# A change to a kernel

A Trainium2 kernel in Tile. Each change is traced through the code before it is run; then its result is given, and at the end why.

## The inputs

From the reference program:

~~~python
D_MODEL = 1024
BATCH = 1
SEQ = 1024
DEPTH = 1
DEC_BATCH = 8
DEC_SEQ = 1
PAST_LEN = 2048
PAGE_SIZE = 128
RW_HEADS = 8
RW_HEAD_DIM = 64
RW_WIDTH = RW_HEADS * RW_HEAD_DIM
DECAY_LORA = 64
ICLR_LORA = 64
GATE_LORA = 128
RW_COLS = 3 * RW_WIDTH + DECAY_LORA + ICLR_LORA + GATE_LORA
GN_EPS = 64e-5
MLA_HEADS = 8
QK_NOPE = 64
QK_ROPE = 32
V_HEAD = 64
Q_LORA = 384
KV_LORA = 256
MLA_COLS = Q_LORA + KV_LORA + QK_ROPE
ROPE_THETA = 10000.0
Q_BLOCK = 128
ATTN_SCALE = (QK_NOPE + QK_ROPE) ** -0.5
IN_COLS = RW_COLS + MLA_COLS + 2 * D_MODEL
N_EXPERTS = 64
TOP_K = 8
N_GROUPS = 8
TOPK_GROUPS = 4
EXPERT_FF = 256
SHARED_FF = 256
ROUTED_SCALE = 2.5
MOE_BLOCK = 128
DN_ALPHA = (2 * DEPTH) ** 0.25
DN_BETA = (8 * DEPTH) ** -0.25
LN_EPS = 1e-5
RMS_EPS = 1e-6
kernel_name = 'hybrid_rwkv7_mla_moe_decode_step'
~~~

The reference program's inputs, by name, type and shape:

~~~text
x_prompt: float32 [1, 1024, 1024]
x_sample: float32 [8, 1, 1024]
c_prompt: float32 [1, 1024]
c_sample: float32 [8, 1024]
cache_ckv: float32 [1, 160, 128, 256]
cache_krope: float32 [1, 160, 128, 32]
state_wkv: float32 [1, 8, 8, 64, 64]
state_shift: float32 [1, 8, 1792]
page_table: int32 [8, 16]
w_ada: float32 [1, 1024, 6144]
b_ada: float32 [1, 6144]
w_in: float32 [1, 1024, 4512]
mu_shift: float32 [1, 1792]
w_decay0: float32 [1, 512]
w_decay_up: float32 [1, 64, 512]
a0: float32 [1, 512]
w_iclr_up: float32 [1, 64, 512]
w_gate_up: float32 [1, 128, 512]
k_k: float32 [1, 512]
k_a: float32 [1, 512]
r_k: float32 [1, 512]
lnx_g: float32 [1, 512]
lnx_b: float32 [1, 512]
w_branch_a: float32 [1, 512, 1024]
g_qnorm: float32 [1, 384]
w_uq: float32 [1, 384, 768]
g_kvnorm: float32 [1, 256]
w_uk: float32 [1, 256, 512]
w_uv: float32 [1, 256, 512]
w_branch_b: float32 [1, 512, 1024]
w_out: float32 [1, 1024, 1024]
ln1_g: float32 [1, 1024]
ln1_b: float32 [1, 1024]
w_router: float32 [1, 1024, 64]
b_router: float32 [1, 64]
w_exp_gate: float32 [1, 64, 1024, 256]
w_exp_up: float32 [1, 64, 1024, 256]
w_exp_down: float32 [1, 64, 256, 1024]
w_sh_gate: float32 [1, 1024, 256]
w_sh_up: float32 [1, 1024, 256]
w_sh_down: float32 [1, 256, 1024]
ln2_g: float32 [1, 1024]
ln2_b: float32 [1, 1024]
~~~

## The kernel

This version passes the check below. Parts that the changes do not touch are left out, as marked.

~~~python
import math
from contextlib import ExitStack, nullcontext
import numpy as np
import concourse.bass as bass
import concourse.tile as tile
from concourse import mybir
F32 = mybir.dt.float32
F32R = mybir.dt.float32r
BF = mybir.dt.bfloat16
I32 = mybir.dt.int32
U32 = mybir.dt.uint32
AF = mybir.ActivationFunctionType
OP = mybir.AluOpType
AX = mybir.AxisListType
PSUM = bass.MemoryType.PSUM
DRAM = bass.MemoryType.DRAM
NT = 1032
NP = 1024
CH = [(0, 344), (344, 344), (688, 344)]
SH = [(0, 384), (384, 384), (768, 264)]
# ... lines 21 to 24 left out
def layout_constants():
# ... lines 26 to 28 left out
    parts = {}
# ... lines 30 to 34 left out
    sel = np.zeros((128, 4, 8))
    for i in range(4):
        sel[p, i, 2 * i + p // 64] = 1
    parts['sel8'] = sel.reshape(128, 32)
# ... lines 39 to 46 left out
    parts['rep32'] = (p[:, None] % 32 == j[None, :] % 32)
# ... lines 48 to 55 left out
    parts['pq'] = (p // 32)[:, None]
# ... lines 57 to 75 left out
STRIDE = 1160
NROW = NT + 128
# ... lines 78 to 88 left out
NB = dict(w=384, egu=NU, ewd=EWD, ed=ED, ep=EP, ey=EY, xt=XT, xg=XG)
FC = 768
FO = 8, 0, 1, 2, 3, 4, 5, 6, 7
NB1 = dict(w=128, egu=2, ewd=2, ed=2, ep=2, ey=1, xt=1, xg=1)
# ... lines 93 to 107 left out
    def tile(self, *a, tag=None, **kw):
        return (self.own if tag in self.tags else self.rest).tile(*a, tag=tag, **kw)
class Kern:
    def __init__(self, ctx, tc, I, O, dbg=None):
        self.ctx, self.tc, self.nc, self.I, self.O = ctx, tc, tc.nc, I, O
        self.dbg = dbg or (lambda *a: None)
        self.ident_n = 0
    def pool(self, name, bufs=1, space=None):
        if space is None:
            return self.ctx.enter_context(self.tc.tile_pool(name=name, bufs=bufs))
        return self.ctx.enter_context(self.tc.tile_pool(name=name, bufs=bufs, space=space))
    def c(self, name):
        late, o, w = COFF[name]
        return self.CN[late][:, o:o + w]
# ... lines 122 to 129 left out
        self.bk = {k: ctx.enter_context(self.tc.tile_pool(name='ps' + k, bufs=v, space=PSUM, reuse_waits='tile'))
                   for k, v in n.items()}
    def ps(self, name, use='mm'):
        return self.bk[use].tile([128, 512], F32, tag=use, name=name)
    def ps2(self, name):
        return self.bk['rw'].tile([128, 2, 512], F32, tag='rw', name=name)
    def tr(self, out, in_, n=None):
        k = in_.shape[0]
        b = in_.base_partition() if hasattr(in_, 'base_partition') else 0
        self.nc.tensor.transpose(out, in_, self.ident[b:b + k, b:b + k])
# ... lines 140 to 151 left out
    def vecs(self, pool):
        nc, I = self.nc, self.I
        rows = pool.tile([48, 128], F32, name='vrows')
        self.voff = {}
        o = 0
        for nm, n in (('mu_shift', 14), ('w_decay0', 4), ('a0', 4), ('k_k', 4), ('k_a', 4), ('r_k', 4),
                      ('lnx_g', 4), ('lnx_b', 4), ('g_qnorm', 3), ('g_kvnorm', 2)):
            nc.gpsimd.dma_start(rows[o:o + n, :], I[nm].rearrange("o (m p) -> (o m) p", p=128))
# ... lines 160 to 162 left out
        ps = self.ps('psv')
        self.tr(ps[:, 0:o], rows[:o, :])
        nc.vector.tensor_copy(self.VT[:, :o], ps[:, 0:o])
        self.omka = self.cp.tile([128, 4], F32, name='omka')
        nc.vector.tensor_scalar(self.omka, self.v('k_a', 0, 4), -1.0, 1.0, op0=OP.mult, op1=OP.add)
# ... lines 168 to 174 left out
        nc, I = self.nc, self.I
# ... lines 176 to 181 left out
        ps = self.ps('psc').rearrange("p (k t) -> p k t", t=64)
# ... lines 183 to 189 left out
        nc, I = self.nc, self.I
# ... lines 191 to 199 left out
    def ada_bias(self, g, pool):
# ... lines 201 to 205 left out
        for q in range(4):
            if (g * 4 + q) // 2 in (1, 4):
                s = self.badd[32 * q:32 * q + 32, :]
                nc.gpsimd.tensor_scalar(s, s, 1.0, None, op0=OP.add)
# ... lines 210 to 224 left out
        nc, I = self.nc, self.I
# ... lines 226 to 245 left out
    def make_h(self, pool):
        nc, I = self.nc, self.I
# ... lines 248 to 256 left out
        for half in range(2):
            for k in range(8):
                x = self.xT[half][:, k]
                cs = slice(half * 512, half * 512 + 512)
                nc.scalar.activation(self.hh[:, k, cs], x, AF.Identity, bias=sh(k), scale=sc(k))
                if k % 2:
                    nc.gpsimd.tensor_scalar(x, x, sc(k), sh(k), op0=OP.mult, op1=OP.add)
                else:
                    nc.vector.tensor_scalar(x, x, sc(k), sh(k), op0=OP.mult, op1=OP.add)
# ... lines 266 to 272 left out
        nc, I, pool = self.nc, self.I, self.wp
# ... lines 274 to 302 left out
    def mix(self, p, i, pool, out=None):
# ... lines 304 to 309 left out
        if out is None:
            nc.vector.scalar_tensor_tensor(p, d, self.v('mu_shift', i), p, op0=OP.mult, op1=OP.add)
        else:
            o1, o2 = out
            nc.vector.scalar_tensor_tensor(o1, d[:, :NP].rearrange("p (c t) -> p c t", t=64), self.v('mu_shift', i),
                                           p[:, :NP].rearrange("p (c t) -> p c t", t=64), op0=OP.mult, op1=OP.add)
            nc.vector.scalar_tensor_tensor(o2, d[:, NP:], self.v('mu_shift', i), p[:, NP:], op0=OP.mult, op1=OP.add)
    def shift_state(self, pool):
        nc, I = self.nc, self.I
        ss = pool.tile([8, 1792], F32, tag='ss', name='ss', bufs=1)
        nc.scalar.dma_start(ss, I['state_shift'][0])
        ps = self.ps('psss').rearrange("p (k t) -> p k t", t=32)
# ... lines 322 to 337 left out
    def stage_b(self, pool):
        nc, I = self.nc, self.I
        P = lambda nm: pool.tile([128, NT], F32, tag='p', name='p' + nm, bufs=7)
# ... lines 341 to 356 left out
        K = []
        sqs = []
        for i in range(4):
            p = self.win([(512 + i * 128, 128)], f'k{i}', P(f'k{i}'))
# ... lines 361 to 366 left out
        for c0, n in CH:
# ... lines 368 to 371 left out
            nc.vector.tensor_scalar(nin[:, c0:c0 + n], ps[0:8, :n], 1e-12, None, op0=OP.add)
        nc.scalar.activation(nin, nin, AF.Sqrt)
        nc.vector.reciprocal(nin, nin)
        xwa = self.win([(1536, 128)], 'xwa', P('xwa'))
        self.mix(xwa, 12, pool)
        nc.scalar.activation(xwa[0:64, :], xwa[0:64, :], AF.Tanh)
        xg = self.win([(1664, 128)], 'xg', P('xg'))
# ... lines 379 to 383 left out
        for i in range(4):
            r = self.win([(i * 128, 128)], f'r{i}', P(f'r{i}'))
            vv = self.win([(1024 + i * 128, 128)], f'v{i}', P(f'v{i}'))
# ... lines 387 to 402 left out
            nc.vector.tensor_tensor_scan(s1[:, :NP], rmask, s1[:, :NP], 0.0, op0=OP.mult, op1=OP.add)
# ... lines 404 to 415 left out
            nc.vector.tensor_scalar(km, a, self.v('k_a', i), self.omka[:, i:i + 1], op0=OP.mult, op1=OP.add)
# ... lines 417 to 434 left out
            nc.gpsimd.tensor_scalar(bv, bv, self.v('lnx_b', i), None, op0=OP.add)
# ... lines 436 to 450 left out
    def mla_norm(self, tl, nm, pool, parts=None):
        nc = self.nc
        for c0, n in CH:
            s = slice(c0, c0 + n)
# ... lines 455 to 474 left out
    def rw_gram(self, i, avr, bk, pool):
        nc = self.nc
        GB = pool.tile([128, 16, 2, 3, 64], F32, tag='G', name=f'G{i}', bufs=2)
        for p in range(4):
            ps = self.ps2('psg')
            for j in range(8):
                c, hh = j // 2, j % 2
                r, x = slice(hh * 64, hh * 64 + 64), p * 4 + c
# ... lines 483 to 495 left out
    def rw_trans(self, i, avr, bk, GB, pool):
        nc = self.nc
        AX = pool.tile([128, 16, 3, 64], F32, tag='AX', name=f'AX{i}', bufs=2)
        for p in range(4):
            x = slice(p * 4, p * 4 + 4)
# ... lines 501 to 546 left out
        ps = self.ps2('psy')
# ... lines 548 to 556 left out
        ps = self.ps2('psp')
# ... lines 558 to 579 left out
    def rw_mq(self, i, avr, pool):
        MQ = pool.tile([128, 16, 2, 64], F32, tag='MQ', name=f'MQ{i}', bufs=2)
        for hh in range(2):
            r = slice(hh * 64, hh * 64 + 64)
# ... lines 584 to 586 left out
    def rw_wu(self, i, GB, AX, T, MQ, pool):
        nc = self.nc
        for p in range(4):
            xs = slice(p * 4, p * 4 + 4)
            ps = self.ps2('psw')
            for c in range(4):
                for hh in range(2):
                    r = slice(hh * 64, hh * 64 + 64)
                    nc.tensor.matmul(ps[r, hh, c * 128:(c + 1) * 128], T[r, p * 4 + c, :],
                                     AX[r, p * 4 + c, hh:hh + 2, :].rearrange("p a b -> p (a b)"), start=True, stop=True)
            for hh in range(2):
                r = slice(hh * 64, hh * 64 + 64)
                nc.scalar.activation(AX[r, xs, hh:hh + 2, :], ps[r, hh].rearrange("p (x a b) -> p x a b", x=4, a=2), AF.Copy)
            ps = self.ps2('psm')
            for c in range(4):
                for hh in range(2):
                    r = slice(hh * 64, hh * 64 + 64)
                    nc.tensor.matmul(ps[r, hh, c * 128:(c + 1) * 128], AX[r, p * 4 + c, 1, :],
                                     GB[r, p * 4 + c, hh, 0:2, :].rearrange("p a b -> p (a b)"), start=True, stop=True)
            for hh in range(2):
                r = slice(hh * 64, hh * 64 + 64)
                m = MQ[r, xs].rearrange("p x a k -> p (x a k)")
                nc.vector.tensor_add(m, m, ps[r, hh])
    def rw_chain(self, i, GB, AX, MQ, pool):
        nc = self.nc
        O = pool.tile([128, 2, 512], F32, tag='OT', name=f'O{i}', bufs=1)
        half = lambda hh: slice(hh * 64, hh * 64 + 64)
        part = lambda ps, rows, hh: ps[half(rows)].rearrange("t (p h v) -> t h p v", p=4, h=2)[:, hh]
# ... lines 615 to 625 left out
        ps = free(0)
        for c in range(4):
# ... lines 628 to 632 left out
            for hh in range(2):
                r = half(hh)
                nc.vector.tensor_tensor(new[r, :, hh, :], part(ps, hh, hh),
                                        self.gL[r, :, i * 4 + c, None].to_broadcast([64, 4, 64]), op=OP.mult)
            for hh in range(2):
                nc.scalar.activation(O[half(c % 2), c // 2].rearrange("t (p h v) -> t h p v", p=4, h=2)[:, hh],
                                     part(ps, 1 - hh, hh), AF.Copy)
# ... lines 640 to 642 left out
        with self.tc.issue_after(nc.sync.dma_start(self.OD[i * 256:(i + 1) * 256].rearrange("(u p) n -> p u n", u=2), O).ins):
            self.zero_some(7)
    def rw_center(self, src, dst, ss, pool):
        V = self.nc.vector
# ... lines 647 to 649 left out
        V.tensor_reduce(m[:n], v3(src), axis=AX.X, op=OP.add)
        V.tensor_scalar(m[:n], m[:n], -1.0 / 64, None, op0=OP.mult)
        V.tensor_tensor(v3(dst), v3(src), m[:n, :, None].to_broadcast([n, 8, 64]), op=OP.add)
        sq = pool.tile([128, 512], F32, tag='osq', name='osq', bufs=1)
        self.nc.scalar.activation(sq[:n], dst[:n], AF.Square)
        V.tensor_reduce(ss, v3(sq), axis=AX.X, op=OP.add)
    def rw_state(self, pool):
        nc = self.nc
        St = pool.tile([128, 4, 64], F32, tag='om2', name='Sf', bufs=1)
        for hh in range(2):
            r = slice(hh * 64, hh * 64 + 64)
            nc.gpsimd.tensor_copy(St[r], self.rwS[0][r, :, hh, :])
        ps = self.ps2('psst')[:, 0]
# ... lines 663 to 707 left out
    def rw_sample_load(self, pool):
        nc, I = self.nc, self.I
        rows = pool.tile([32, 5, 128], F32, tag='srow', name='srow', bufs=1)
        sD = self.sD = self.dr.tile([4, 2, 5, 8, 64], F32, name='sD')
        for g, n in ((0, 4), (4, 1)):
# ... lines 713 to 715 left out
            nc.scalar.activation(rows[:, g:g + n, :].rearrange("p a b -> p (a b)"), ps[0:32, :n * 128], AF.Copy)
        for hp in range(4):
            for e in range(2):
                nc.sync.dma_start(sD[hp, e].rearrange("j b k -> b j k"), rows[hp * 8:hp * 8 + 8, :, e * 64:e * 64 + 64])
# ... lines 720 to 724 left out
    def rw_sample(self, hp, pool):
        nc, I = self.nc, self.I
        oS, sa = self.soS, self.ssa
        bc = lambda t: t[:, :, None].to_broadcast([128, 8, 64])
        S = pool.tile([128, 8, 64], F32, tag='sS', name='sS', bufs=2)
        V = pool.tile([128, 5, 8, 64], F32, tag='svb', name='svb', bufs=2)
# ... lines 731 to 736 left out
        nc.vector.tensor_reduce(sa[:, hp], tmp, axis=AX.X, op=OP.add)
# ... lines 738 to 745 left out
        nc.vector.tensor_reduce(oS[:, hp, :], tmp, axis=AX.X, op=OP.add)
# ... lines 747 to 757 left out
        ps = self.ps('psos')
# ... lines 759 to 762 left out
    def rw_out(self, pool):
# ... lines 764 to 767 left out
        nc.vector.tensor_scalar(rs, self.oss, 1.0 / 64, 64e-5, op0=OP.mult, op1=OP.add)
# ... lines 769 to 771 left out
        for t in range(9):
# ... lines 773 to 784 left out
            if t % 4 == 3 or t == 8:
                c0 = t // 4 * 512
                w = min(512, NT - c0)
                s = slice(c0, c0 + w)
                for i in range(4):
# ... lines 790 to 793 left out
                    nc.vector.scalar_tensor_tensor(d, ps[:, :w], self.v('lnx_g', i), d, op0=OP.mult, op1=OP.add)
# ... lines 795 to 798 left out
        nc, I = self.nc, self.I
# ... lines 800 to 820 left out
    def mla_rope(self, X, pool):
        nc = self.nc
        for c0, n in CH:
            s = slice(c0, c0 + n)
# ... lines 825 to 840 left out
    def mla_q(self, hp, pool):
        nc = self.nc
        for c0, n in CH:
            s = slice(c0, c0 + n)
# ... lines 845 to 853 left out
    def mla_kr(self, pool):
# ... lines 855 to 857 left out
        for c0, n in CH:
            s = slice(c0, c0 + n)
# ... lines 860 to 872 left out
    def mla_rows(self, gs, pool):
        nc, O = self.nc, self.O
        for g in gs:
            n = 128 if g < 8 else 8
            s = slice(g * 128, g * 128 + n)
# ... lines 878 to 895 left out
            V = pool.tile([128, 512], F32, tag='V', name=f'V{t}', bufs=6)
# ... lines 897 to 899 left out
    def mla_kn(self, hp, kv, pool):
        nc = self.nc
        for c in range(2):
            s = slice(c * 512, c * 512 + 512)
# ... lines 904 to 912 left out
    def mla_scores(self, qt, qT, kT, rinv, pool):
# ... lines 914 to 925 left out
        st = pool.tile([128, 8], F32, tag='st', name='st', bufs=5)
        for j, (c0, n, ps) in enumerate(sc):
            nc.vector.tensor_reduce(st[:, j:j + 1], ps[:, :n], axis=AX.X, op=OP.max)
        if len(sc) == 2:
            nc.vector.tensor_tensor(st[:, 0:1], st[:, 0:1], st[:, 1:2], op=OP.max)
        nc.vector.tensor_scalar(st[:, 2:3], st[:, 0:1], -SCALE, None, op0=OP.mult)
        p = pool.tile([128, 1024], F32, tag='pr', name='pr', bufs=2)
        pT = pool.tile([128, 8, 128], F32, tag='pT', name='pT', bufs=PT)
        for j, (c0, n, ps) in enumerate(sc):
            nc.scalar.activation(p[:, c0:c0 + n], ps[:, :n], AF.Exp, bias=st[:, 2:3], scale=SCALE, accum_out=st[:, 4 + j:5 + j])
# ... lines 936 to 943 left out
        if len(sc) == 2:
            nc.vector.tensor_add(st[:, 4:5], st[:, 4:5], st[:, 5:6])
        nc.vector.reciprocal(rinv, st[:, 4:5])
# ... lines 947 to 953 left out
        ps = self.ps('pspv', 'at')
# ... lines 955 to 963 left out
        nc, I = self.nc, self.I
# ... lines 965 to 990 left out
    def mla_load(self, hp):
        nc = self.nc
        for e in range(2):
            h = 2 * hp + e
            q, k = self.qt[h % 4], self.kt[h % 4]
            r, a = slice(e * 64, e * 64 + 64), QUAD.index(h % 4) * 32
# ... lines 997 to 1003 left out
        V = pool.tile([128, 8, 128], F32, tag='V', name=f'Va{hp}', bufs=1)
# ... lines 1005 to 1012 left out
    def page_rows(self, pool):
        nc, I = self.nc, self.I
        idx = self.pidx = self.cp.tile([128, 2, 8], I32, name='pidx')
# ... lines 1016 to 1021 left out
        nc.vector.tensor_scalar(idf, idf, 16.0, self.c('p16'), op0=OP.mult, op1=OP.add)
        nc.vector.tensor_copy(idx, idf)
    def sample_queries(self, pool):
# ... lines 1025 to 1035 left out
        pq = [self.ps(f'psql{e}', 'mm') for e in range(2)]
        for hp in range(4):
            for e in range(2):
                r = slice(e * 64, e * 64 + 64)
                for ct in range(2):
                    o = (ct * 4 + hp) * 8
                    nc.tensor.matmul(pq[e][:, o:o + 8], ukT[r, hp, ct * 128:(ct + 1) * 128], self.qS[r, hp, :],
                                     start=True, stop=True)
        for e in range(2):
            for ct in range(2):
                nc.vector.tensor_copy(qlT[:, ct, :, e:8:2],
                                      pq[e][:, ct * 32:ct * 32 + 32].rearrange("p (h b) -> p b h", h=4))
# ... lines 1048 to 1050 left out
        for X in range(2):
# ... lines 1052 to 1054 left out
            nc.tensor.matmul(pr[:, X * 32:X * 32 + 32], self.c('rep32'), bd.rearrange("p a b -> p (a b)"),
# ... lines 1056 to 1060 left out
    def mla_sample(self, pool):
        nc, I = self.nc, self.I
# ... lines 1063 to 1084 left out
        def front(b):
# ... lines 1086 to 1112 left out
            R = [slice(32 * q, 32 * q + 32) for q in range(4)]
# ... lines 1114 to 1157 left out
        ps = self.ps('psml', 'at')
# ... lines 1159 to 1173 left out
        nc.vector.tensor_reduce(sm, ml[:, 1, :].rearrange("p (q h) -> p h q", q=4), axis=AX.X, op=OP.add)
# ... lines 1175 to 1177 left out
        ps = self.ps('pswt', 'at')
# ... lines 1179 to 1190 left out
        ps = self.ps('psol', 'at')
        for ct in range(2):
            for b in range(8):
                o = (ct * 8 + b) * 8
                nc.tensor.matmul(ps[:, o:o + 8], oP[:, b, ct * 128:(ct + 1) * 128], self.c('rep32')[:, 0:8], start=True, stop=True)
        nc.vector.tensor_add(olT.rearrange("p a b h -> p (a b h)"), olT.rearrange("p a b h -> p (a b h)"), ps[:, 0:128])
        ps = self.ps('psov', 'at')
# ... lines 1198 to 1203 left out
    def split(self, hi, lo, src, act=True):
# ... lines 1205 to 1209 left out
        self.last_split = nc.vector.tensor_sub(lo, src, hi.bitcast(F32))
# ... lines 1211 to 1213 left out
    def branch(self, wname, gate0, parts, chunks, pool, done):
        nc, I = self.nc, self.I
        W = {}
# ... lines 1217 to 1221 left out
        def one(m, c0, n):
            s = slice(c0, c0 + n)
# ... lines 1224 to 1236 left out
    def parts_of(self, chunks, rows):
        parts = {}
        for c0, n in chunks:
            parts[c0] = []
            for k in range(4):
                p = [self.op.tile([128, BC[0][1]], F32R, tag='p', name='op' + c, bufs=OP_)[:, :n] for c in 'hl']
                for f, src in rows(k):
# ... lines 1244 to 1251 left out
        parts = self.parts_of(BC, lambda k: [(0, self.OT[k])])
# ... lines 1253 to 1256 left out
        parts = self.parts_of(BC, lambda k: [(0, self.obT[:, k]), (NP, self.obS[:, k])])
# ... lines 1258 to 1271 left out
    def rows_bn(self, u, n, pool):
        nc = self.nc
        st = pool.tile([128, 2, 6], F32, tag='bst', name='bst', bufs=3)
        for j in range(2):
            nc.vector.bn_stats(st[:n, j, :], u[:n, j * 512:(j + 1) * 512])
        mv = pool.tile([128, 2], F32, tag='bmv', name='bmv', bufs=3)
        nc.vector.bn_aggr(mv[:n], st[:n].rearrange("p a b -> p (a b)"))
# ... lines 1279 to 1283 left out
    def tail_setup(self, pool):
        nc, I = self.nc, self.I
# ... lines 1286 to 1291 left out
        V = nc.vector
# ... lines 1293 to 1315 left out
        self.IT = self.lp.tile([128, 3], I32, name='IT')
        for j in range(3):
            nc.gpsimd.tensor_scalar(self.IT[:, j:j + 1], self.c('pidx'), float(SH[2][0] + 128 * j), None, op0=OP.add)
        self.selacc = self.lp.tile([128, 10, 64], BF, name='selacc')
        nc.vector.memset(self.selacc, 0.0)
    def route_setup(self, pool):
# ... lines 1322 to 1324 left out
        self.dest = pool.tile([128, 9, 8], I32, name='dest')
        self.ebase = pool.tile([128, 64], F32, name='ebase')
        nc.gpsimd.tensor_scalar(self.ebase, self.c('iota64'), float(STRIDE), 1.0, op0=OP.mult, op1=OP.add)
        self.pairs = pool.tile([128, 9, 8, 2], F32, name='pairs')
        for t in range(9):
            nc.gpsimd.tensor_scalar(self.pairs[:, t, :, 0], self.c('pidx').to_broadcast([128, 8]), float(t * 128), None, op0=OP.add)
    def moe_scratch(self, pool):
        nc = self.nc
        self.h2D = self.dr.tile([NROW, 1024], F32, name='h2D')
        self.accD = [self.dr.tile([NROW, 1024], F32, name=f'accD{j}') for j in range(2)]
# ... lines 1335 to 1339 left out
        self.zeros = [(self.h2D, NT)] + [(self.accD[0], r) for r in range(SH[2][0], NROW, 128)] + [(self.accD[1], r) for r in range(0, NROW, 128)]
        self.zero = z
        with self.tc.issue_after(self.h_done.ins):
# ... lines 1343 to 1348 left out
    def wout_weights(self, pool, rpool):
        nc, I = self.nc, self.I
        self.woh = [pool.tile([128, 1024], F32R, name=f'woh{k}') for k in range(8)]
        self.wol = [pool.tile([128, 1024], F32R, name=f'wol{k}') for k in range(8)]
        for k in range(8):
            for hf in range(2):
                s = slice(hf * 512, hf * 512 + 512)
# ... lines 1356 to 1359 left out
        V = self.nc.vector
# ... lines 1361 to 1373 left out
    def tail(self, t, pool):
        nc, I = self.nc, self.I
        n = 128 if t < 8 else 8
        r0 = t * 128
        md = self.md[t // 8]
        x = pool.tile([128, 1024], F32, tag='tx', name='tx', bufs=2)
        src = I['x_prompt'][0, r0:r0 + n, :] if t < 8 else I['x_sample'].rearrange("b o d -> (b o) d")
        nc.sync.dma_start(x[:n], src)
        mp = pool.tile([128, 2, 8, 128], F32, tag='tm', name='tm', bufs=2)
        for c0, w in BC:
            a, e = max(c0, r0), min(c0 + w, r0 + n)
            if a < e:
                nc.sync.dma_start(mp.rearrange("p j k t -> p (j k) t")[:, :, a - r0:e - r0],
                                  self.mD[c0].bitcast(F32).rearrange("j k p t -> p (j k) t")[:, :, a - c0:e - c0])
        u = pool.tile([128, 1024], F32, tag='tu', name='tu', bufs=2)
        for hf in range(2):
            s = slice(hf * 512, hf * 512 + 512)
# ... lines 1391 to 1395 left out
        nc.vector.scalar_tensor_tensor(u[:n], x[:n], ALPHA, u[:n], op0=OP.mult, op1=OP.add)
# ... lines 1397 to 1415 left out
        nc.sync.dma_start(self.h2D[r0:r0 + n, :], h[:n])
# ... lines 1417 to 1424 left out
    def route(self, t, n, hT, pool):
        nc = self.nc
        r0 = t * 128
        V = nc.vector
        ps = self.ps('psrt')
        for k in range(8):
            nc.tensor.matmul(ps[:n, :64], hT[:, k, :n], self.wr[:, k, :], start=(k == 0), stop=(k == 7))
        W = lambda nm, w, dt=F32, bufs=2: pool.tile([128, w], dt, tag='r' + nm, name='r' + nm, bufs=bufs)
        s = W('s', 64)
        nc.scalar.activation(s[:n], ps[:n, :64], AF.Sigmoid)
        sb = W('sb', 64)
        V.tensor_add(sb[:n], s[:n], self.br[:n])
        hi, lo = W('hi', 32), W('lo', 32)
        v = sb[:n].rearrange("p (g e) -> p g e", g=8)
# ... lines 1439 to 1448 left out
            V.tensor_tensor(l3[:, :, 0:w], a, b, op=OP.max)
            V.tensor_tensor(h3[:, :, 0:w], h3[:, :, 0:w], h3[:, :, w:2 * w], op=OP.max)
        gs = W('gs', 8)
        V.tensor_tensor(gs[:n], h3[:, :, 0], l3[:, :, 0], op=OP.add)
        gm = W('gm', 8)
        V.max(gm[:n], gs[:n])
        V.tensor_copy(self.gtop[:n, t, 0:4], gm[:n, 0:4])
        gx = W('gx', 8)
        V.match_replace(gx[:n], self.gtop[:n, t, :], gs[:n], BIG)
        V.tensor_tensor(gx[:n], gx[:n], gs[:n], op=OP.is_equal)
        V.scalar_tensor_tensor(v, gx[:n, :, None].to_broadcast([n, 8, 8]), -1e30, v, op0=OP.mult, op1=OP.add)
        mx = W('mx', 8)
        V.max(mx[:n], sb[:n])
# ... lines 1462 to 1468 stand in the diff
            nc.tensor.matmul(pp[:n, :64], self.onebf[:, :n], self.selacc[:, q, :], start=(q == done[0]), stop=False)
        nc.tensor.matmul(pp[:n, :64], self.triu[:n, :n], sel, start=not done, stop=True)
        key = W('key', 64)
        V.tensor_add(key[:n], self.ebase[:n], pp[:n, :64])
        V.tensor_mul(key[:n], key[:n], sel)
        kx = W('kx', 8)
        V.max(kx[:n], key[:n])
        di = self.dest[:, t]
        V.tensor_scalar(di[:n], kx[:n], -1.0, None, op0=OP.add)
        wt = W('wt', 8)
        sw = pool.tile([128, 8, 64], F32, tag='rsw', name='rsw', bufs=1)
        for j in range(8):
            V.scalar_tensor_tensor(sw[:n, j, :], key[:n], kx[:n, j:j + 1], s[:n], op0=OP.is_equal, op1=OP.mult,
                                   accum_out=wt[:n, j:j + 1])
        sm = W('sm', 1)
        V.tensor_reduce(sm[:n], wt[:n], axis=AX.X, op=OP.add)
# ... lines 1485 to 1487 left out
        for j in range(8):
            i = nc.gpsimd.indirect_dma_start(out=self.tabD, in_=pr[:n, j, :], in_offset=None,
                                             out_offset=bass.IndirectOffsetOnAxis(ap=di[:n, j:j + 1], axis=0))
            for o in self.scat:
                self.tc.declare_no_dep(i.ins, o.ins, reason="distinct slots of the table")
            self.scat.append(i)
    def rank(self, pool):
        nc = self.nc
        V = nc.vector
        ps = self.ps('pscnt', 'tr')
        for q in range(9):
            nc.tensor.matmul(ps[0:64, 0:64], self.onebf[:, 0:64], self.selacc[:, q, :], start=(q == 0), stop=(q == 8))
        for q in range(9):
            nc.tensor.matmul(ps[0:64, 64:65], self.selacc[:, q, :], self.onebf[:, 0:1], start=(q == 0), stop=(q == 8))
        cr = pool.tile([64, 65], F32, name='cr')
        V.tensor_copy(cr, ps[0:64, 0:65])
        a, b = pool.tile([64, 64], F32, name='rka'), pool.tile([64, 64], F32, name='rkb')
        V.tensor_scalar(a, cr[:, 0:64], cr[:, 64:65], None, op0=OP.is_gt)
        V.scalar_tensor_tensor(b, cr[:, 0:64], cr[:, 64:65], self.c('elow')[0:64, 0:64], op0=OP.is_equal, op1=OP.mult)
        V.tensor_add(a, a, b)
        rk = pool.tile([64, 1], F32, name='rk')
        V.tensor_reduce(rk, a, axis=AX.X, op=OP.add)
        R = pool.tile([64, 64], F32, name='rkR')
        V.tensor_scalar(R, self.c('iota64')[0:64], rk, None, op0=OP.is_equal)
        ec = pool.tile([64, 2], F32, name='rkec')
        V.tensor_copy(ec[:, 0:1], self.c('pidx')[0:64])
        V.tensor_copy(ec[:, 1:2], cr[:, 64:65])
        ebc = pool.tile([64, 2, 128], F32, name='ebc')
        for j in range(2):
            V.tensor_copy(ebc[:, j, :], ec[:, j:j + 1].to_broadcast([64, 128]))
        ps = self.ps('psek', 'tr')
        for j in range(2):
            nc.tensor.matmul(ps[:, j * 64:j * 64 + 64], ebc[:, j, :], R, start=True, stop=True)
        ek = pool.tile([128, 128], F32, name='ek')
        V.tensor_copy(ek, ps[:, 0:128])
        self.eid = self.lp.tile([1, 64], I32, name='eid')
        V.tensor_copy(self.eid, ek[0:1, 0:64])
        ps = self.ps('psei', 'tr')
        nc.tensor.matmul(ps[0:64, 0:1], R, self.c('pidx')[0:64], start=True, stop=True)
        er = pool.tile([64, 1], I32, name='er')
        V.tensor_copy(er, ps[0:64, 0:1])
        self.rows = pool.tile([64, STRIDE, 2], F32, name='trows')
        nc.gpsimd.indirect_dma_start(out=self.rows.rearrange("r s w -> r (s w)"), out_offset=None,
                                     in_=self.tabD.rearrange("(e s) w -> e (s w)", s=STRIDE),
                                     in_offset=bass.IndirectOffsetOnAxis(ap=er, axis=0))
        self.ek = ek
    def blocks(self, pool):
        nc = self.nc
        V = nc.vector
# ... lines 1537 to 1540 left out
        nb = pool.tile([128, 64], F32, name='nb')
        V.tensor_scalar(nb, ov, 0.0, None, op0=OP.is_gt)
        t = pool.tile([128, 64], F32, name='ovt')
        for k in range(1, 9):
            V.tensor_scalar(t, ov, 128.0 * k, None, op0=OP.is_gt)
            V.tensor_add(nb, nb, t)
        cum = pool.tile([128, 64], F32, name='cum')
        one = pool.tile([128, 64], F32, name='one64')
        V.memset(one, 1.0)
        V.tensor_tensor_scan(cum, one, nb, 0.0, op0=OP.mult, op1=OP.add)
# ... lines 1551 to 1553 left out
        st = pool.tile([128, 64], F32, name='cst')
        V.tensor_sub(st, cum, nb)
        V.tensor_scalar(ov, st, self.c('pidx'), None, op0=OP.is_le)
        V.tensor_mul(t, t, ov)
        V.tensor_scalar(st, st, self.c('pidx'), -128.0, op0=OP.subtract, op1=OP.mult)
        V.tensor_add(st, st, cap)
        V.tensor_mul(st, st, t)
        V.tensor_mul(t, t, ek[:, 0:64])
        bl = pool.tile([128, 2], F32, name='bl')
        V.tensor_reduce(bl[:, 0:1], t, axis=AX.X, op=OP.add)
        V.tensor_reduce(bl[:, 1:2], st, axis=AX.X, op=OP.add)
        V.scalar_tensor_tensor(bl[:, 1:2], bl[:, 0:1], float(STRIDE), bl[:, 1:2], op0=OP.mult, op1=OP.add)
        bi = pool.tile([128, 2], I32, name='bi')
        V.tensor_copy(bi, bl)
        self.blkD = self.dr.tile([128, 2], I32, name='blkD')
        with self.tc.issue_after(self.last_load.ins):
            nc.sync.dma_start(self.blkD, bi)
    def keep(self):
        t = self.lp.tile([128, 128], F32, name='ident2')
        self.nc.gpsimd.tensor_copy(t, self.ident)
        self.ident = t
    def lists(self, pool):
        nc = self.nc
# ... lines 1577 to 1597 stand in the diff
        V.tensor_scalar(self.IC, ps[:, 0:256].rearrange("p (j r) -> p j r", j=4), 2.0, self.c('ph'), op0=OP.mult, op1=OP.add)
        self.WC = self.lp2.tile([128, 2, 4, 64], F32, name='WC')
        ps = self.ps('psrw', 'tr')
        for w, (nm, n) in enumerate((('rep64', 64), ('rep32', 32))):
            nc.tensor.matmul(ps[:, w * 256:w * 256 + 256], self.c(nm)[0:n], self.LW[0:n].rearrange("p j r -> p (j r)"),
                             start=True, stop=True)
        V.tensor_copy(self.WC.rearrange("p a j r -> p (a j r)"), ps)
    def up_load(self, src, pool):
        nc = self.nc
        gu = []
        for half in range(2):
            t = pool.tile([128, 2, 4, 256], F32, tag='egu', name='egu', bufs=self.nb['egu'])
            for j in range(2):
# ... lines 1611 to 1614 left out
    def down_load(self, src, pool):
        nc = self.nc
        wd = []
        for k in range(2):
            t = pool.tile([128, 1024], F32, tag='ewd', name='ewd', bufs=self.nb['ewd'])
# ... lines 1620 to 1627 left out
    def part(self, src, pool, tag, bufs):
        shape = list(src.shape)
        hi = pool.tile(shape, F32R, tag=tag + 'h', name=tag + 'h', bufs=bufs)
        lo = pool.tile(shape, F32R, tag=tag + 'l', name=tag + 'l', bufs=bufs)
        self.split(hi, lo, src)
        return hi, lo
    def gather_x(self, C, idx, out, pool):
        nc = self.nc
        h4 = self.h2D.rearrange("n (q c) -> (n q) c", q=4)
        for j in range(-(-C // 128)):
            n = min(128, C - j * 128)
            G = -(-n // 32)
            X = self.gpool.tile([128, 4, 256], F32, tag='xg', name='xg', bufs=self.nb['xg'])
# ... lines 1641 to 1647 left out
    def x_parts(self, C, idx, pool):
        xh = pool.tile([128, 8, self.nb['w']], F32R, tag='xh', name='xh', bufs=1)
        xl = pool.tile([128, 8, self.nb['w']], F32R, tag='xl', name='xl', bufs=1)
        new = lambda j, n: pool.tile([128, 8, 128], F32, tag='xt', name='xt', bufs=self.nb['xt'])[:, :, :n]
        for j, n, t in self.gather_x(C, idx, new, pool):
            s = slice(j * 128, j * 128 + n)
# ... lines 1654 to 1663 left out
    def swish(self, h, g, u, pool):
        n, w = h.shape
        sg = pool.tile([128, max(256, self.nb['w'])], F32, tag='esg', name='esg', bufs=2)
# ... lines 1667 to 1669 left out
    def h_tile(self, pool):
        return pool.tile([128, max(256, self.nb['w'])], F32, tag='eh', name='eh', bufs=2)
# ... lines 1672 to 1680 left out
    def hT_parts(self, pool):
        return [pool.tile([128, 2, self.nb['w']], F32R, tag='eh' + c, name='eh' + c, bufs=EH) for c in 'hl']
    def up_wide(self, C, gu, xh, xl, pool, parts=()):
# ... lines 1684 to 1686 left out
        ps = [self.ps('psup') for _ in range(4)]
        for kk in range(4):
            w = parts[kk] if kk < len(parts) else self.part(gu[kk], pool, 'ep', self.nb['ep'])
            for m in range(2):
                s = slice(m * 128, m * 128 + 128)
# ... lines 1692 to 1717 left out
    def up_rows(self, C, gu, xh, xl, pool):
        p = self.ps('psup')
        for kk in range(0, 8, 2):
            w = self.part(gu[kk // 2], pool, 'ep', self.nb['ep'])
# ... lines 1722 to 1733 left out
    def down_wide(self, C, wd, hh, hl, done, pool):
        nc = self.nc
        w = [self.part(wd[k], pool, 'ed', self.nb['ed']) for k in range(2)]
        for j in range(-(-C // 128)):
            n = min(128, C - j * 128)
            s = slice(j * 128, j * 128 + n)
            y = pool.tile([128, 1024], F32, tag='ey', name='ey', bufs=self.nb['ey'])
            for hf in range(2):
                c = slice(hf * 512, hf * 512 + 512)
# ... lines 1743 to 1746 left out
    def down_rest(self, r, j, wd, h, Q, pool):
        nc = self.nc
        C, D = 128 // Q, 1024 // Q
        py = self.ps('psy', 'y')
# ... lines 1751 to 1755 left out
        self.add_rows(y[:, 0:D], self.IC[:, j, r:r + 1] if Q == 2 else self.IG[:, j, 0, r:r + 1], Q)
# ... lines 1757 to 1761 left out
    def add_rows(self, y, idx, q):
        self.nadd += 1
        acc = self.accD[self.nadd % 2].rearrange("n (q c) -> (n q) c", q=q)
        self.nc.gpsimd.indirect_dma_start(out=acc, in_=y, in_offset=None,
                                          compute_op=OP.add, out_offset=bass.IndirectOffsetOnAxis(ap=idx, axis=0))
# ... lines 1767 to 1772 left out
        ps = self.ps('psup')
# ... lines 1774 to 1786 left out
                nc.tensor.matmul(pt[e * 64:e * 64 + 64, 0:64], h, cols[:, e], start=True, stop=True)
        nc.scalar.activation(hT[:, :, :C], pt[:, 0:2 * C].rearrange("p (k s) -> p k s", k=2), AF.Copy)
        self.down_rest(r, 0, wd, [hT[:, k, :C] for k in range(2)], Q, pool)
    def x_rows(self, C, idx, pool):
        return self.x_plain(C, idx, pool) if C <= 64 or 128 < C < 200 else self.x_parts(C, idx, pool)
    def many(self, C, w, x, ia, wt, pool, r=None, first=None, j0=0, **kw):
        nc = self.nc
        gu, wd = w
        if 128 < C < 200:
            hh, hl, hs = self.up_mid(C, gu, x, pool)
        else:
            hh, hl, hs = (self.up_rows if C <= 128 else self.up_wide)(C, gu, *x, pool, **kw)
        def done(j, n, hf, y, ps):
# ... lines 1800 to 1806 stand in the diff
        self.down_wide(C - n, wd, hh, hl, done, pool)
        if n:
            o = C - n
            self.down_rest(r, j0 + o // 128, wd, [h[:, o:o + 128 // q] for h in hs], q, pool)
    def staging(self, c0, C, pool):
        tag = 'xt' if c0 else 'ey'
        for j in range(0, C, 128):
            n = min(128, C - j)
            t = pool.tile([128, 1024], F32, tag=tag, name=tag, bufs=self.nb[tag]).rearrange("p (k t) -> p k t", k=8)
            self.nc.sync.dma_start(t[:, :, :n], self.h2TD[(c0 + j) // 128][:, :, :n])
            yield j, n, t
    def x_tiles(self, pool):
        return [pool.tile([128, 8, self.nb['w']], F32R, tag=c, name=c, bufs=1) for c in ('xh', 'xl')]
    def shared_rows(self, c0, C, pool, st=None, x=None):
        xh, xl = x or self.x_tiles(pool)
        for j, n, t in st or self.staging(c0, C, pool):
            self.split(xh[:, :, j:j + n], xl[:, :, j:j + n], t[:, :, :n])
        return xh, xl
    def order(self):
        out = []
        for r in ORDER:
            c = CAPS[r]
            out += [(r, 0, c)] if c <= self.nb['w'] else [(r, 0, 256), (r, 2, c - 256)]
        return out
    def shared_src(self):
        return [self.I[nm] for nm in ('w_sh_gate', 'w_sh_up', 'w_sh_down')]
    def shared(self, a, w, x, pool, **kw):
        if a < 2:
            self.many(SH[a][1], w, x, None, lambda j, n: 1.0, pool, first=SH[a][0], **kw)
        else:
            self.many(SH[a][1], w, x, lambda j, n: self.IT[:n, j:j + 1], lambda j, n: 1.0, pool, **kw)
    def shared_first(self, pool):
        src = self.shared_src()
        x = self.x_tiles(pool)
        st = self.staging(*SH[0], pool)
# ... lines 1842 to 1850 stand in the diff
    def moe(self, pool):
        nc = self.nc
        order = [(-1, 0, SH[1][1])] + self.order()
        order.insert([r for r, _, _ in order].index(SP), (-2, 0, SH[2][1]))
        loads, w, x, src = [self.last_load] * 3, {}, {}, {}
        def up(q):
            r, j0, C = order[q]
            if r == -1:
                w[q] = self.shw
            elif r == -2:
                src[q] = self.shared_src()
                w[q] = [self.up_load(src[q], pool), None]
            elif j0:
                w[q] = w[q - 1]
            else:
                with self.tc.issue_after(loads[q].ins):
# ... lines 1867 to 1872 left out
        def rows(q):
            r, j0, C = order[q]
            x[q] = self.x_rows(C, lambda j, g: self.IG[:, j0 + j, g, r:r + 1], pool) if r >= 0 else self.shared_rows(*SH[-r], pool)
        up(0)
        down(0)
        rows(0)
        up(1)
        for q, (r, j0, C) in enumerate(order):
            if q + 2 < len(order):
                up(q + 2)
            if q + 1 < len(order):
                down(q + 1)
                rows(q + 1)
            if r < 0:
                self.shared(-r, w[q], x[q], pool)
            elif C <= 64:
                self.few(r, w[q], x[q], pool)
            else:
                self.many(C, w[q], x[q], lambda j, n: self.IS[:n, j0 + j, r:r + 1], lambda j, n: self.LW[:n, j0 + j, r:r + 1],
                          pool, r, j0=j0)
    def overflow(self, pool):
        nc = self.nc
        V = nc.vector
        nblk = self.lp.tile([1, 1], I32, name='nblk')
        with self.tc.issue_after(self.last_swish.ins):
            V.tensor_copy(nblk, self.nblkf)
        with self.tc.issue_after(self.last_load.ins):
            n = nc.values_load(nblk[0:1, 0:1], min_val=0, max_val=MAXBLK)
        with self.tc.For_i(0, n, 1) as i:
            bi = pool.tile([1, 2], I32, tag='obi', name='obi', bufs=1)
# ... lines 1903 to 1910 left out
            nc.tensor.matmul(ps[:, 0:4], self.c('rep32'), lq, start=True, stop=True)
            ig = pool.tile([128, 4], I32, tag='oig', name='oig', bufs=1)
            V.tensor_scalar(ig, ps[:, 0:4], 4.0, self.c('pq'), op0=OP.mult, op1=OP.add)
            ia = pool.tile([128, 1], I32, tag='oia', name='oia', bufs=1)
# ... lines 1915 to 1918 left out
    def final_loads(self, early, pool):
# ... lines 1920 to 1923 left out
        with self.tc.issue_after(self.last_load.ins):
# ... lines 1925 to 1927 left out
        with self.tc.issue_after(self.last_load.ins):
# ... lines 1929 to 1933 left out
    def final(self, pool):
        nc, I, O = self.nc, self.I, self.O
        V = nc.vector
        T = lambda nm, w=1024, bufs=3: pool.tile([128, w], F32, tag=nm, name=nm, bufs=bufs)
        accs = {}
        for t in FO:
            n = 128 if t < 8 else 8
            accs[t] = [T(f'fa{j}', bufs=8) for j in range(2)]
            for j in range(2):
                nc.sync.dma_start(accs[t][j][:n], self.accD[j][t * 128:t * 128 + n, :])
# ... lines 1944 to 1948 left out
        for t in FO:
            n = 128 if t < 8 else 8
            r0 = t * 128
# ... lines 1952 to 1957 left out
            else:
                for hf in range(2):
                    s = slice(hf * 512, hf * 512 + 512)
# ... lines 1961 to 1964 left out
            for g in range(2):
                ps = self.ps('psfx', 'y')
                p = slice(g * 64, g * 64 + 64)
                for k in range(8):
                    self.tr(ps[:n].rearrange("t (p k) -> t k p", k=8)[:, k, :], x[p, k, :n])
                s = slice(g * 512, g * 512 + 512)
# ... lines 1971 to 1982 left out
            for e, c in ((V, slice(0, FC)), (nc.gpsimd, slice(FC, 1024))):
                e.tensor_add(u[:n, c], u[:n, c], self.b2[:n, c])
            dst = O['y_prompt'][0, r0:r0 + n, :] if t < 8 else O['y_sample'].rearrange("b o d -> (b o) d")
            nc.sync.dma_start(dst, u[:n])
def layer(tc, I, O, dbg=None):
    nc = tc.nc
    with ExitStack() as ctx:
        K = Kern(ctx, tc, I, O, dbg)
        sb = lambda nm, side=None: tc.tile_pool(name=nm, bufs=1, side=side, reuse_waits='tile')
        K.setup()
        with ExitStack() as hw:
            K.hpool = hw.enter_context(sb('h'))
            K.wp = hw.enter_context(sb('w'))
            with ExitStack() as b:
                K.banks(b, mm=8)
                with sb('ada') as A:
                    with sb('vec') as V:
# ... lines 2000 to 2008 left out
                with sb('proj') as B:
                    K.stage_b(B)
            rank = ctx.enter_context(sb('rank', 'right'))
            with tc.issue_after(K.h_done.ins):
                K.constants(rank, 1)
            mwx = ctx.enter_context(ExitStack())
            mw = mwx.enter_context(sb('mw', 'right'))
            with ExitStack() as b:
                K.banks(b, mm=5, mq=3)
                with ExitStack() as n:
                    with sb('qraw') as Q:
                        with sb('srw') as S:
# ... lines 2021 to 2028 left out
                        K.mla_scratch(mwx.enter_context(sb('qp', 'right')))
                        N = n.enter_context(sb('norm', 'right'))
                        K.mla_norm(K.mq, 'g_qnorm', N, K.qp)
                        K.gate()
                    N2 = n.enter_context(sb('norm2'))
# ... lines 2034 to 2048 left out
        with sb('prepw', 'right') as W, sb('prep', 'right') as P, ExitStack() as b:
            K.banks(b, mm=8)
            K.mla_prep(P, W)
        mwx.close()
        with ExitStack() as o:
            with sb('attn', 'right') as M, sb('rwkv') as R, ExitStack() as b:
# ... lines 2055 to 2057 left out
            B = o.enter_context(sb('obT'))
# ... lines 2059 to 2062 left out
            K.op = o.enter_context(sb('OT'))
            with sb('smla', 'right') as M:
                with sb('orw') as R:
                    sample = K.mla_sample(M)
                    next(sample)
                    with tc.issue_after(K.scored[0].ins):
# ... lines 2069 to 2071 left out
                B = o.enter_context(sb('br'))
                K.branch_a(B)
            K.lp = ctx.enter_context(sb('lists', 'right'))
            K.route_setup(ctx.enter_context(sb('rs', 'right')))
            tx = ctx.enter_context(ExitStack())
            T = tx.enter_context(sb('tail', 'right'))
# ... lines 2078 to 2080 left out
            W = wx.enter_context(sb('wo', 'right'))
            with sb('wor', 'right') as P:
                K.wout_weights(W, P)
            K.branch_b(B)
        with ExitStack() as b:
            K.banks(b, mm=4, wo=4)
            K.keep()
            with sb('tok') as P:
                for t in TO:
                    K.tail(t, P)
                    if t == 0:
                        K.sample_rows(P)
        tx.close()
        K.lp2 = ctx.enter_context(sb('lists2', 'right'))
        K.cc.close()
        K.banks(ctx, y=3, tr=1, mm=4)
        with sb('exp') as E1, sb('expw') as E2:
# ... lines 2098 to 2109 stand in the diff
                K.moe(E)
        with sb('fine', 'right') as G, sb('fin') as F:
            K.final_loads(G, F)
            with sb('ovf') as E:
                K.nb, K.gpool, K.xpool = NB1, E, E
                K.overflow(E)
            with sb('finw') as W:
                K.final(W)
_CONST = {'cn0': CARR[0], 'cn1': CARR[1], 'rope': ROPE, 'tab0': table_start()}
_INS = ['x_prompt', 'x_sample', 'c_prompt', 'c_sample', 'cache_ckv', 'cache_krope', 'state_wkv', 'state_shift',
        'page_table', 'w_ada', 'b_ada', 'w_in', 'mu_shift', 'w_decay0', 'w_decay_up', 'a0', 'w_iclr_up', 'w_gate_up',
        'k_k', 'k_a', 'r_k', 'lnx_g', 'lnx_b', 'w_branch_a', 'g_qnorm', 'w_uq', 'g_kvnorm', 'w_uk', 'w_uv',
        'w_branch_b', 'w_out', 'ln1_g', 'ln1_b', 'w_router', 'b_router', 'w_exp_gate', 'w_exp_up', 'w_exp_down',
# ... lines 2123 to 2131 left out
    arrays, I, O = {}, {}, {}
# ... lines 2133 to 2135 left out
        I[name] = nc.dram_tensor(f"in_{name}_dram", a.shape, mybir.dt.from_np(a.dtype), kind="ExternalInput").ap()
# ... lines 2137 to 2142 left out
~~~

## The check

Each version is built for the chip and then run in the instruction-level simulator with its race detector on. The run must end, and the outputs must be finite and agree with the reference within bounds. A version can fail by a data race, a semaphore race, a deadlock, NaN or inf, wrong values, a read of memory that it has not written, or a refusal by the build. The simulator fills memory that was never written with NaN and refuses most reads of bytes that still belong to an earlier tile. Tile gives a tile its slot at its first write; tiles of one tag take their slots in the order in which the code first writes them, while other ready work may be reordered; a deadlock over slots is found when the kernel is built. The race detector takes semaphore waits and drains, with what follows from them, as order. Queue order serves between TensorE's matmuls and transposes, except in the row-tile case below; on another engine it does not order a compute instruction's write after an earlier compute instruction's read, whatever the distance. It also counts as data races, when nothing orders them, two engines on one PSUM bank and 32-partition quadrant, reads included; two matmuls from different row tiles of one tiling mode into one bank and quadrant; and two Pool instructions in which different Q7 cores both read or both write the same 16 partitions, the cores being counted from each operand's start partition. A wait on an engine's compute instruction covers its earlier compute instructions. Most reads of SBUF or PSUM bytes last written under another tensor's name are refused, padding included.

## Change 1, to the kernel above

~~~diff
--- before.py
+++ after.py
@@ -1462,7 +1462,7 @@
         sx = W('sx', 64)
         V.match_replace(sx[:n], mx[:n], sb[:n], BIG)
         sel = self.selacc[:n, t, :]
-        V.tensor_tensor(sel, sx[:n], sb[:n], op=OP.not_equal)
+        self.last_sel = V.tensor_tensor(sel, sx[:n], sb[:n], op=OP.not_equal)
         pp = self.ps('pspos')
         done = TO[:TO.index(t)]
         for q in done:
@@ -1577,21 +1577,25 @@
         V = nc.vector
         rows = self.rows
         L = [(pool, self.lp2)[w].tile([128, 4, 64], F32, name=f'L{w}') for w in range(2)]
+        ps = self.ps('pslt', 'tr')
         for w in range(2):
-            ps = self.ps('pslt', 'tr')
             for j in range(4):
-                self.tr(ps[:, j * 64:j * 64 + 64], rows[:, j * 128:(j + 1) * 128, w])
-            V.tensor_copy(L[w].rearrange("p j r -> p (j r)"), ps[:, 0:256])
+                self.tr(ps[:, (w * 4 + j) * 64:(w * 4 + j) * 64 + 64], rows[:, j * 128:(j + 1) * 128, w])
+        for w in range(2):
+            V.tensor_copy(L[w].rearrange("p j r -> p (j r)"), ps[:, w * 256:w * 256 + 256])
         tok, self.LW = L
+        self.IG = self.lp2.tile([128, 4, 4, 64], I32, name='IG')
+        for g in range(0, 4, 2):
+            ps = self.ps('psrp', 'tr')
+            for a in range(2):
+                s = slice((g + a) * 32, (g + a) * 32 + 32)
+                nc.tensor.matmul(ps[:, a * 256:a * 256 + 256], self.c('rep32')[s], tok[s].rearrange("p j r -> p (j r)"),
+                                 start=True, stop=True)
+            for a in range(2):
+                V.tensor_scalar(self.IG[:, :, g + a, :], ps[:, a * 256:a * 256 + 256].rearrange("p (j r) -> p j r", j=4), 4.0,
+                                self.c('pq'), op0=OP.mult, op1=OP.add)
         self.IS = self.lp2.tile([128, 4, 64], I32, name='IS')
         V.tensor_copy(self.IS, tok)
-        self.IG = self.lp2.tile([128, 4, 4, 64], I32, name='IG')
-        for g in range(4):
-            ps = self.ps('psrp', 'tr')
-            s = slice(g * 32, g * 32 + 32)
-            nc.tensor.matmul(ps[:, 0:256], self.c('rep32')[s], tok[s].rearrange("p j r -> p (j r)"), start=True, stop=True)
-            V.tensor_scalar(self.IG[:, :, g, :], ps[:, 0:256].rearrange("p (j r) -> p j r", j=4), 4.0, self.c('pq'),
-                            op0=OP.mult, op1=OP.add)
         ps = self.ps('psrh', 'tr')
         nc.tensor.matmul(ps[:, 0:256], self.c('rep64')[0:64], tok[0:64].rearrange("p j r -> p (j r)"), start=True, stop=True)
         self.IC = self.lp2.tile([128, 4, 64], I32, name='IC')
@@ -1800,7 +1804,7 @@
             self.scaled(y[:n, hf * 512:hf * 512 + 512], ps[:n, :], wt(j, n), hf)
             if hf and first is not None:
                 r0 = first + j * 128
-                nc.gpsimd.dma_start(self.accD[0][r0:r0 + n, :], y[:n])
+                nc.scalar.dma_start(self.accD[0][r0:r0 + n, :], y[:n])
             elif hf:
                 self.add_rows(y[:n], ia(j, n), 1)
         n, q = (0, 0) if r is None else self.rest(C)
@@ -1842,9 +1846,10 @@
         with self.tc.high_priority(offset=1500):
             st = list(st)
             gu = self.up_load(src, pool)
-        self.shared_rows(*SH[0], pool, st, x)
         w = self.shw = gu, self.down_load(src, pool)
-        parts = [self.part(w[0][i], pool, 'ep', self.nb['ep']) for i in range(3)]
+        with self.tc.issue_after(self.last_sel.ins):
+            self.shared_rows(*SH[0], pool, st, x)
+            parts = [self.part(w[0][i], pool, 'ep', self.nb['ep']) for i in range(3)]
         yield
         self.shared(0, w, x, pool, parts=parts)
         yield
@@ -2098,12 +2103,12 @@
             K.nb = NB
             E = Pools(E1, E2, ('ey', 'egu', 'xl', 'eph', 'epl'))
             shared = K.shared_first(E)
-            next(shared)
             with sb('rkt', 'right') as P:
-                with tc.issue_after(K.last_split.ins):
-                    K.rank(P)
+                K.rank(P)
                 next(shared)
-                K.lists(P)
+                next(shared)
+                with tc.high_priority(offset=1000):
+                    K.lists(P)
                 K.blocks(P)
             with sb('xg', 'right') as G, sb('xs', 'right') as X:
                 K.gpool, K.xpool = G, X
~~~

### Trace

1. Hunks in order.
- `route`: stores the handle `self.last_sel`; the instruction is unchanged.
- `lists`, first part: one `pslt` tile (tag `tr`, pool with `tr=1`) takes all eight transposes, columns 0:512; the two copies follow.
- `lists`, second part: `IG` now comes from two `psrp` tiles, each with two matmuls (columns 0:256 and 256:512) whose operands start at partitions `(g + a) * 32`; the `IS` copy moves after it.
- `many.done`: the store of `y` into `accD[0]` moves from the GpSimd queue to the ScalarE queue.
- `shared_first`: `down_load` (tag `ewd`) moves before `shared_rows`; the splits into `xh`, `xl`, `eph`, `epl` are traced under `issue_after(self.last_sel.ins)`.
- `layer`: `rank` is traced first and loses its `issue_after(K.last_split.ins)`; both `next(shared)` follow it; `lists` gets `high_priority(offset=1000)`.

2. `last_sel`. Does the name exist when `shared_first` reads it? It is set in `route(t, ...)`, whose call site is left out; `route` fills `selacc[:n, t, :]` for the tiles of `TO`, and `rank` reads all nine slices, so `route` has been traced in the `tail` phase, which precedes `sb('exp')`. The generator body runs at the first `next(shared)`, later still. The edge points from an earlier VectorE instruction to later ones, so it closes no cycle.

3. The `pslt` tile. `self.ps` returns `[128, 512]` fp32, 2048 bytes a partition, one bank. `rows` is `[64, STRIDE, 2]`; each input `rows[:, j*128:(j+1)*128, w]` is `[64, 128]`, so each output is `[128, 64]`.
- w=0, j=0: columns 0:64. w=0, j=3: 192:256.
- w=1, j=0: 256:320. w=1, j=3: 448:512, the end of the bank.
The copies read 0:256 into `L0` and 256:512 into `L1`, each `4 * 64 = 256` wide. Every column read is written by a transpose under this tile's name.

4. Do these eight writes into one bank conflict? All inputs start at partition 0 with k=64, and `tr` takes `self.ident[0:64, 0:64]`, so all eight sit in the same row tile and queue order serves. None accumulates; a transpose that clears the bank's written-bits leaves the data of the earlier columns. The VectorE copies are a different engine on the same bank within one tensor, which Tile serialises, and they are traced after the last transpose. This part holds.

5. The `psrp` loop, by hand. `for g in range(0, 4, 2)` allocates one tile per g, and the inner loop issues
`nc.tensor.matmul(ps[:, a * 256:a * 256 + 256], self.c('rep32')[s], tok[s]..., start=True, stop=True)`.
- g=0, a=0: `s` = 0:32, K=32, M=128, N=256; output partitions 0:128, bytes 0:1024 of the bank.
- g=0, a=1: `s` = 32:64, K=32; output partitions 0:128, bytes 1024:2048 of the same bank.
- g=2, a=0: `s` = 64:96, bytes 0:1024 of the next tile, again the single `tr` bank.
- g=2, a=1: `s` = 96:128, bytes 1024:2048.
M=128 follows from `parts['rep32'] = (p[:, None] % 32 == j[None, :] % 32)` and from the output slice `ps[:, ...]` over all partitions.

6. Which row tiles are these? The Trainium skill, "TensorE: Matmul & The Clock Gate", states that the row of the tile position is the partition at which the two operands start in SBUF, and that K=32 matmuls in distinct row groups run concurrently. So a=0 runs in row tile 0 and a=1 in row tile 32, both in the same 32-row tiling mode. Each writes all four quadrants of one bank.

7. Does anything order the pair? Before the change each g took its own tile: `ps = self.ps('psrp', 'tr')` stood inside `for g in range(4)`, and with one `tr` slot the matmul of g+1 had to wait for the release of tile g, that is for the `V.tensor_scalar` that read it, which had itself waited on matmul g. That chain of semaphore waits is what the change removes between a=0 and a=1: both VectorE reads now come in a second loop, after both matmuls.
- The two matmuls write disjoint columns and read the same `tok` and the same constant, so no data dependency lies between them.
- Tile's bank tracking serialises two different engines; two TensorE instructions get queue order only.
- The waits on `tok` (the copy into `L0`) and on the slot (the copies out of `pslt`) are both met at a=0 and precede both matmuls; neither is a wait on the completion of matmul a=0.
No wait or drain stands between them.

8. What follows from that? The Trainium skill, "PSUM — Partial Sum Buffer", states that different row tiles may not access one bank at the same time, that software must synchronise them, and that two such writes into one bank and quadrant raise the collision error. The check counts exactly this case as a data race, and excludes it from queue order. The pair at g=0 (rows 0 and 32) is the first instance, g=2 (rows 64 and 96) the second. It depends on no schedule: a matmul of `shared` landing between the two on the TensorE queue might carry a wait, but only a wait that follows from the completion of matmul a=0 would order them, and the only readers of that output are the two `tensor_scalar` ops, which read the bank both matmuls write.

9. Values, apart from the race. `start=True` at a=1 clears bits, not data, so columns 0:256 survive. `IG[:, :, g + a, :]` receives `4 * tok + pq` for g+a = 0..3, as before. `IS` reads `tok`, written earlier; its readers are in `moe`.

10. The store on ScalarE. `y` and `accD[0]` are both fp32, with no cast and no accumulate, so a hardware-generated DMA is legal. Rows 0:384 and 384:768 are not in the zero list (`range(SH[2][0], NROW, 128)`), so this store is their first write; the later `add_rows` on `accD` are tracked on the DRAM tile and wait on its completion semaphore rather than on a shared queue.

11. The reordering. `rank` reads `selacc`, `onebf`, `tabD`, none of which `shared_first` writes. Tag `tr` is first written in the order `pscnt`, `psek`, `psei`, `pslt`, `psrp`, `psrh`, `psrw`, unless the unseen expert lines use it; each is released by a VectorE read that needs nothing later. `down_load` takes two `ewd` tiles earlier; the three `ep` parts are as many as before. The counts `EWD` and `EP` are left out. Pool `rkt` now opens before the first tiles of `E` are traced, but the same tiles were live together before; the total cannot be formed.

12. Weighing. Steps 2 to 4 and 9 to 11 show no fault in the printed lines; a deadlock or space refusal at build is possible only through unseen counts. Steps 5 to 8 give a fault present in the instruction stream itself: two K=32 matmuls from row tiles 0 and 32 into one bank with queue order alone. The race detector should report it in `lists` at g=0.

Verdict before the run: it fails with a data race (chance of passing: 4 in 100).

### Result

The version failed with a data race.

~~~text
PsumBankConflict: PSUM bank conflict (core 0): PE WRITE(psrp_13616) and the earlier PE WRITE(psrp_13616) both use PSUM bank 3, partitions 0-31, and nothing orders them: the earlier instruction is PE instruction #7299 and engine PE is only synchronized with PE instructions through #7298. PSUM collision: two Tensor Engine matmuls from different row tiles (stationary operands at SBUF partitions 0 and 32, tiling mode 32x128) write the same PSUM bank quadrant (partitions 0-127 and 0-127) without ordering. The PE array runs different row tiles of one tiling mode concurrently; on trn2 this is NRT error 1004 (PSUM_COLLISION) at 4 or more fp32 columns per matmul and silently wrong sums at 1-2 columns.
Prior Instruction I-13617 :  PE Matmult wait:S[DVE_49]>=1825 out=[dt.float32@psrp_13616_set:[[512, 128], [1, 256]]] in=[dt.float32@L0_13602_set:[[256, 32], [1, 256]], dt.float32@CN1_2756_set+136:[[784, 32], [1, 128]]] start_tensor_calc=True stop_tensor_calc=True tile_size=(32, 128) tile_position=(0, 0) 
Current Instruction I-13618 :  PE Matmult out=[dt.float32@psrp_13616_set+256:[[512, 128], [1, 256]]] in=[dt.float32@L0_13602_set+8192:[[256, 32], [1, 256]], dt.float32@CN1_2756_set+25224:[[784, 32], [1, 128]]] start_tensor_calc=True stop_tensor_calc=True tile_size=(32, 128) tile_position=(32, 0)  update:S[PE_49]+=2
~~~

## Trying a fix

Steps 5 to 8 found it: PE instructions #7298 and #7299 (I-13617, I-13618) are the `a=0` and `a=1` matmuls into `psrp_13616`, bank 3, from row tiles 0 and 32. A repair must put each `tensor_scalar` read and slot release before the next row tile.

~~~diff
--- before.py
+++ after.py
@@ -1586,13 +1586,10 @@
         tok, self.LW = L
         self.IG = self.lp2.tile([128, 4, 4, 64], I32, name='IG')
-        for g in range(0, 4, 2):
+        for g in range(4):
             ps = self.ps('psrp', 'tr')
-            for a in range(2):
-                s = slice((g + a) * 32, (g + a) * 32 + 32)
-                nc.tensor.matmul(ps[:, a * 256:a * 256 + 256], self.c('rep32')[s], tok[s].rearrange("p j r -> p (j r)"),
-                                 start=True, stop=True)
-            for a in range(2):
-                V.tensor_scalar(self.IG[:, :, g + a, :], ps[:, a * 256:a * 256 + 256].rearrange("p (j r) -> p j r", j=4), 4.0,
-                                self.c('pq'), op0=OP.mult, op1=OP.add)
+            s = slice(g * 32, g * 32 + 32)
+            nc.tensor.matmul(ps[:, 0:256], self.c('rep32')[s], tok[s].rearrange("p j r -> p (j r)"), start=True, stop=True)
+            V.tensor_scalar(self.IG[:, :, g, :], ps[:, 0:256].rearrange("p (j r) -> p j r", j=4), 4.0, self.c('pq'),
+                            op0=OP.mult, op1=OP.add)
         self.IS = self.lp2.tile([128, 4, 64], I32, name='IS')
         V.tensor_copy(self.IS, tok)
~~~

With one `tr` slot, each `psrp` matmul waits for the VectorE read of the previous tile, which waited for its matmul, so all four row tiles are ordered. The merged `pslt` tile, the early `IG`, the priorities and the ScalarE store remain. No SBUF or PSUM is added. The first fault may have hidden another in the reordered `shared` work or in the store, but the printed lines show none. Chance of passing: 87 in 100.

The patched version passed the check.

The run confirms that one `psrp` tile per `g`, with its read inside the loop, removes the race; the patched version was not run on a chip. The fault is cured, with the paired matmuls given up. One reading is wrong: "PE instructions #7298 and #7299 (I-13617, I-13618)". The message gives #7299 to the earlier instruction, I-13617; #7298 is how far PE is synchronized, and I-13618 has no number there. The sentence that begins "A repair must" is also too strict: a separate bank for each row tile, or any wait that covers the first matmul, would also remove the fault. No hunk was tested alone.

## Why change 1 failed

The rule, in the message and in the Trainium skill, "PSUM — Partial Sum Buffer": different row tiles of one tiling mode must not write one bank and quadrant unsynchronised, even at disjoint columns.

The original kernel used the same four row tiles, each with its own tile in the one `tr` slot, so each matmul waited for the `tensor_scalar` that read the previous result.

A chip would be harmed: message and skill page agree on error 1004 at this width.

The trace in hindsight. Steps 6 and 7 decided it, and they hold. Step 8 goes too far with "It depends on no schedule": a wait on an engine's compute instruction covers its earlier compute instructions, so a wait that follows from another matmul placed between the two would order them as well, without a reader of the first output. In the run nothing of the kind stood between them.

Step 2 rested on the left-out call of `route`, step 11 on the unseen `EWD`, `EP` and the SBUF total. The build accepted the patched version, which settles the deadlock and space doubts. It keeps the shared `pslt` tile, the ScalarE store and the reordering, and the check found no fault in them, as steps 3, 4, 10 and 11 expected. The g=2 pair (rows 64 and 96) went unreported, since the message names only the first pair; the patched version does not have it.

To carry over. When a change packs several matmuls into one PSUM tile, compare the start partitions of their SBUF operands: with K below 128, one tiling mode and different starts they are different row tiles, and on shared output quadrants they need separate banks, a wait or an explicit drain, whatever columns they write.
